# A change to a kernel

A Trainium2 kernel in Tile for eight cores. Each change is traced through the code before it is run; then its result is given, and at the end why.

## The inputs

From the reference program:

~~~python
D_MODEL = 1024
BATCH = 1
SEQ = 512
DEPTH = 2
CHUNK = 64
N_MEM = 256
HEAD_DIM = 64
A_HEADS = 6
A_WIDTH = A_HEADS * HEAD_DIM
A_DECAY_LORA = 32
A_ICLR_LORA = 32
A_VRES_LORA = 32
A_GATE_LORA = 64
A_GN_EPS = 64e-5
A_PROJ = 3 * A_WIDTH + A_DECAY_LORA + A_ICLR_LORA + A_GATE_LORA
B_HEADS = 6
B_WIDTH = B_HEADS * HEAD_DIM
B_PREV_CHUNKS = 8
B_BAND = (B_PREV_CHUNKS + 1) * CHUNK
REL_MAX = 256
N_REL = CHUNK - 1 + REL_MAX + 1
C_GROUPS = 4
C_GROUP_DIM = 64
C_WIDTH = C_GROUPS * C_GROUP_DIM
POOL_WINDOWS = (2, 4, 8, 16)
MIX_WIDTH = A_WIDTH + B_WIDTH + C_WIDTH
IN_PROJ = A_PROJ + 3 * B_WIDTH + C_WIDTH
X_HEADS = 4
X_HEAD_DIM = D_MODEL // X_HEADS
D_FF = 2816
RMS_EPS = 1e-6
NEG_INF = -1e30
kernel_name = "hybrid_rwkv7_chunkattn_pool_macaron"
~~~

The reference program's inputs, by name, type and shape, before any split over the cores:

~~~text
x: bfloat16 [1, 512, 1024]
mem: bfloat16 [1, 256, 1024]
norm_ffn1: bfloat16 [2, 1024]
ffn1_wi: bfloat16 [2, 1024, 5632]
ffn1_wo: bfloat16 [2, 2816, 1024]
norm_mix: bfloat16 [2, 1024]
w_in: bfloat16 [2, 1024, 2688]
w_out: bfloat16 [2, 1024, 1024]
a_mu: bfloat16 [2, 1280]
a_w0: bfloat16 [2, 384]
a_w_up: bfloat16 [2, 32, 384]
a_a0: bfloat16 [2, 384]
a_a_up: bfloat16 [2, 32, 384]
a_g_up: bfloat16 [2, 64, 384]
a_k_k: bfloat16 [2, 384]
a_k_a: bfloat16 [2, 384]
a_r_k: bfloat16 [2, 6, 64]
a_gn_g: bfloat16 [2, 384]
a_gn_b: bfloat16 [2, 384]
a_v0: bfloat16 [1, 384]
a_v_down: bfloat16 [1, 384, 32]
a_v_up: bfloat16 [1, 32, 384]
b_q_gain: bfloat16 [2, 64]
b_k_gain: bfloat16 [2, 64]
b_rel_bias: bfloat16 [2, 6, 320]
c_pool_w: bfloat16 [2, 4, 64, 64]
c_pool_scale: bfloat16 [2, 256]
norm_cross: bfloat16 [2, 1024]
norm_mem: bfloat16 [2, 1024]
x_wq: bfloat16 [2, 1024, 1024]
x_wkv: bfloat16 [2, 1024, 2048]
x_wo: bfloat16 [2, 1024, 1024]
x_q_gain: bfloat16 [2, 256]
x_k_gain: bfloat16 [2, 256]
norm_ffn2: bfloat16 [2, 1024]
ffn2_wi: bfloat16 [2, 1024, 5632]
ffn2_wo: bfloat16 [2, 2816, 1024]
~~~

## The kernel

This version passes the check below. Parts that the changes do not touch are left out, as marked.

~~~python
import numpy as np
import ml_dtypes
import concourse.bass as bass
from concourse import mybir
from concourse.kernels.custom_comms import mesh
BF = mybir.dt.bfloat16
H = mybir.dt.float16
FR = mybir.dt.float32r
F32 = mybir.dt.float32
I32 = mybir.dt.int32
ALU = mybir.AluOpType
ACT = mybir.ActivationFunctionType
AX = mybir.AxisListType.X
G8 = [list(range(8))]
W8 = ("core_a", "core_b", "hbm")
L, D, T, DFF = 2, 1024, 512, 2816
HT = 256
FS = DFF // 8
FJ = [(0, 128), (128, 128), (256, 96)]
EPS = 1e-6
GN_EPS = 64e-5
EM = float(np.exp(-0.5))
CS = 2.0 ** -5
def input_shard_spec():
    return {
        "ffn1_wo": (None, None, W8),
        "ffn2_wo": (None, None, W8),
        "w_out": (None, None, W8),
        "x_wo": (None, None, W8),
        "norm_mix": (None, W8),
        "norm_cross": (None, W8),
        "norm_ffn2": (None, W8),
        "x_wq": (None, None, ("core_a", "core_b")),
    }
# ... lines 35 to 57 left out
def _bands():
    i = np.arange(128)
    p, f = i[:, None], i[None, :]
    out = np.zeros((2, 128, 6, 128), np.float32)
    for c, wins in enumerate(((2, 4), (8, 16))):
        for g, win in enumerate(wins):
            inw = (p <= f) & (p > f - win)
            cnt = np.minimum(f + 1, win).astype(np.float32)
            out[c, :, 3 * g + 0] = inw / cnt - (p == f)
            out[c, :, 3 * g + 1] = inw / float(win) - (p == f)
            out[c, :, 3 * g + 2] = ((p - 128) > (f - win)) / float(win)
    return out.reshape(2, 128, 768).astype(np.float16)
def _relsel():
    x = np.arange(640)
    idx = np.clip(511 - x, -63, 256) + 63
    j = np.zeros((384, 640), np.float32)
    j[idx, x] = 1.0
    return j.astype(ml_dtypes.bfloat16)
def kernel(tc, ins, outs):
    nc = tc.nc
    V, S, G, PE, SY = nc.vector, nc.scalar, nc.gpsimd, nc.tensor, nc.sync
    pid = nc.s_assert_within(SY.snap(SY.partition_id()), 0, 7, skip_runtime_bounds_check_because='core index is in 0..7')
    s6 = nc.s_assert_within(SY.snap((pid + 2) >> 3), 0, 1, skip_runtime_bounds_check_because='core index is in 0..7')
    s7 = nc.s_assert_within(SY.snap((pid + 1) >> 3), 0, 1, skip_runtime_bounds_check_because='core index is in 0..7')
    hd = nc.s_assert_within(SY.snap(pid - s6 - s7), 0, 5, skip_runtime_bounds_check_because='core index is in 0..7')
    vcol = nc.s_assert_within(SY.snap(pid * 64 + s6 * 1280 + s7 * 64), 0, 2688 - 64 - 768, skip_runtime_bounds_check_because='core index is in 0..7')
    acol = nc.s_assert_within(SY.snap(pid * 64 + s6 * 64 + s7 * 64), 0, 2688 - 64 - 2048, skip_runtime_bounds_check_because='core index is in 0..7')
    cn, carr = _consts()
    cdram = nc.inline_tensor(carr, name="k_consts")
# ... lines 87 to 97 left out
    erev = nc.dram_tensor("k_erev", [L, 640], BF)
    import contextlib
    es = contextlib.ExitStack()
    with es:
        S.preload_act_table_set("exp_and_others")
# ... lines 103 to 111 left out
        def P(shape, dt, tag):
            return cp.tile(shape, dt, name=tag, tag=tag)
        ONE = set("mvg mvT mvd mdv nhd fsg oxb oot xsq xpr nst nhf nhl xqT nsq mk2 mt1 mav mkr fth mkn mbo myc mpts selL".split())
        def W(shape, dt, tag):
            return (w1 if tag in ONE else wk).tile(shape, dt, name=tag, tag=tag)
        def W3(shape, tag):
            return w3.tile(shape, FR, name=tag, tag=tag)
        def RX(shape, tag, dt=H):
            return rx.tile(shape, dt, name=tag, tag="rx")
        def W1(shape, tag, dt=H, name=None):
            return w1.tile(shape, dt, name=name or tag, tag=tag)
        def ps(pool, shape, dt=F32, tag="t"):
            return pool.tile(shape, dt, name=f"ps_{tag}", tag=tag)
        def acc():
            return ps(pacc, [128, 512], F32, "acc")
        def sm(shape=(128, 512), dt=F32):
            t = ps(psm, [128, 512] if dt == F32 else [128, 1024], dt, "sm" if dt == F32 else "sm")
            return t
        def rw():
            return ps(prw, [128, 512], F32, "rw")
        NF = cn.index("tot") + 1
# ... lines 133 to 140 left out
        CR = {n: conr[:, i * 128:(i + 1) * 128] for i, n in enumerate(cn[:NF])}
        C = {n: con[:, i * 128:(i + 1) * 128] for i, n in enumerate(cn[NF:])}
# ... lines 143 to 158 left out
        def wtile(key, shape):
            nm = key[0].replace("ffn1", "ffn").replace("ffn2", "ffn")
            pool, tag = (wp, nm) if nm in ("ffn_wi", "ffn_wo") else \
                (cp, nm)
            wt[key] = pool.tile(shape, BF, name="w_" + "_".join(map(str, key)), tag="w_" + tag)
            return wt[key]
        def q(fn):
            pend.append(fn)
        def dma(out, in_):
            return SY.dma_start(out=out, in_=in_)
        def load_wi(l, nm):
            t = wtile((nm + "_wi", l), [128, 8, 2 * FS])
            src = ins[nm + "_wi"][l].rearrange("(k p) f -> p k f", p=128)
            for k in range(0, 8, 4):
                for c in (0, 1):
                    q(lambda k=k, c=c: dma(t[:, k:k + 4, c * FS:(c + 1) * FS],
                                           src[:, k:k + 4, bass.ds(pid * FS + c * DFF, FS)]))
        def load_wo(l, nm):
            t = wtile((nm + "_wo", l), [128, 8, 3, 128])
            src = ins[nm + "_wo"][l].rearrange("(r h) c -> r (h c)", h=FS)
            for z in (0, 4):
                q(lambda z=z: dma(t[:, z:z + 4, 0:2, :].rearrange("p r j c -> p r (j c)"),
                                  src[z:z + 4, 0:256 * 128].rearrange("r (p x) -> p r x", x=256)))
            q(lambda: dma(t[0:96, :, 2, :], src[:, 256 * 128:].rearrange("r (p x) -> p r x", x=128)))
        def load_mix(l):
            t = wtile(("win", l), [128, 8, 512])
            src = ins["w_in"][l].rearrange("(k p) f -> p k f", p=128)
            cols = [(0, 64 * pid, 64), (64, 64 * pid + 384, 64),
                    (128, vcol + 768, 64), (192, 1152, 128),
                    (320, 64 * pid + 1280, 64), (384, 64 * pid + 1664, 64),
                    (448, acol + 2048, 64)]
            for o, c, n in cols:
                if isinstance(c, int):
                    q(lambda o=o, c=c, n=n: dma(t[:, :, o:o + n], src[:, :, c:c + n]))
                else:
                    q(lambda o=o, c=c, n=n: dma(t[:, :, o:o + n], src[:, :, bass.ds(c, n)]))
        def load_wout(l):
            t = wtile(("wout", l), [128, 8, 128])
            s = ins["w_out"][l]
            q(lambda: dma(t[0:64, 0:6, :], s[0:384].rearrange("(h p) c -> p h c", p=64)))
            q(lambda: dma(t[64:128, 0:6, :], s[384:768].rearrange("(h p) c -> p h c", p=64)))
            q(lambda: dma(t[:, 6:8, :], s[768:1024].rearrange("(h p) c -> p h c", p=128)))
        def load_kv(l):
            t = wtile(("xk", l), [128, 8, 256])
            src = ins["x_wkv"][l].rearrange("(k p) f -> p k f", p=128)
            q(lambda: dma(t[:], src[:, :, bass.ds((pid >> 1) * 256, 256)]))
            t2 = wtile(("xv", l), [128, 8, 128])
            q(lambda: dma(t2[:], src[:, :, bass.ds(pid * 128 + 1024, 128)]))
            t3 = wtile(("xo", l), [128, 8, 128])
            q(lambda: dma(t3[:], ins["x_wo"][l].rearrange("(k p) c -> p k c", p=128)))
        def load_q(l):
            t = wtile(("xq", l), [128, 8, 256])
            q(lambda: dma(t[:], ins["x_wq"][l].rearrange("(k p) c -> p k c", p=128)))
        plan = {}
        def place(keys):
            n = len(keys)
            for z, fn in enumerate(pend):
                plan.setdefault(keys[z * n // len(pend)], []).append(fn)
            pend.clear()
        def flush():
            for fn in pend:
                fn()
            pend.clear()
        def pump(key, inst):
            for fn in plan.pop(key, []):
                d = fn()
                tc.add_manual_dep(d.ins, inst.ins.name,
                                  mybir.DependencyInfo(mybir.DependencyClass.Sync, mybir.DependencyReason.DATA),
                                  reason="pace")
        SY.dma_start(out=grow[0:2, :], in_=ins["norm_ffn1"][:, bass.ds(pid * 128, 128)])
# ... lines 229 to 239 left out
        NV = 320 + 128 + 6 * 64 + 128
        NR = NV + 640
        row = cp.tile([2, NR], BF, name="row", tag="memT")
        def rowload(o, n, src):
            SY.dma_start(out=row[:, o:o + n], in_=src)
# ... lines 245 to 294 left out
        relj = cp.tile([128, 3, 640], BF, name="relj", tag="w_xq")
        dma(relj[:], rdram.rearrange("(k p) c -> p k c", p=128))
        memt = []
        def load_mem(t):
            if t == 0:
                memt.append(RX([128, 2, 1024], "memin", BF))
            return dma(memt[0][:, t, :], ins["mem"][0, t * 128:(t + 1) * 128, :])
        load_mix(0)
        q(lambda: dma(bands[:], bdram[bass.ds(s7, 1), :, :].rearrange("o p c -> (o p) c")))
        place([("in", 0, "ffn1", h, j) for h in range(2) for j in range(3)])
        for t in range(2):
            q(lambda t=t: load_mem(t))
        load_kv(0)
        load_wout(0)
        place([("pr", 0, 0, t) for t in range(2)] + [("lp", 0, 0, t) for t in range(2)])
        for l in range(L):
            load_wi(l, "ffn2")
            load_wo(l, "ffn2")
            load_q(l)
            place([("neu", l, 0, v) for v in range(5)] + [("pr", l, 1, t) for t in range(2)])
            if l == 0:
                load_mix(1)
                place([("neu", 0, 1, v) for v in range(5)])
                load_kv(1)
                load_wout(1)
                place([("x", 0, 0), ("x", 0, 1)])
                load_wi(1, "ffn1")
                place([("in", 0, "ffn2", 1, 2)])
                load_wo(1, "ffn1")
                place([("out", 0, "ffn2", 1)])
        gps = sm(dt=BF)
        PE.transpose(gps[:, 0:32], grow[0:32, :], ident[0:32, 0:32])
        gcol = P([128, 32], F32, "gcol")
        V.tensor_copy(out=gcol[:], in_=gps[:, 0:32])
        xr = [P([128, HT], F32, f"xr{h}") for h in range(2)]
        Sx = [P([128, HT], F32, f"Sx{h}") for h in range(2)]
        sinv = [P([128, 2], F32, f"sinv{h}") for h in range(2)]
        meaner = P([8, 2], FR, "meaner")
        V.tensor_scalar(out=meaner[:], in0=onesR[0:8, 0:2].bitcast(F32), scalar1=1.0 / D, scalar2=None, op0=ALU.mult)
        isel = P([128, 128], BF, "isel")
        V.tensor_scalar(out=isel[:], in0=ident, scalar1=seln[:, 0:1], scalar2=None, op0=ALU.mult)
        vb = {}
        def prep_params(l):
            sl = W([2, 128], BF, "selL")
            V.tensor_copy(out=sl[:], in_=ident[0:2, l:l + 1].to_broadcast([2, 128]))
            t = W1([128, NR], "A4", BF, "vbt")
            tk = P([128, 704], BF, f"vb{l}")
            o = 0
            while o < NR:
                n = min(512, NR - o)
                p = sm()
                PE.matmul(p[:, 0:n], lhsT=sl[:], rhs=row[:, o:o + n], start=True, stop=True)
                S.copy(out=t[:, o:o + n], in_=p[:, 0:n])
                o += n
                yield 0.5
            V.tensor_copy(out=tk[:, 0:320], in_=t[:, 0:320])
            V.tensor_copy(out=tk[:, 320:704], in_=t[:, 448:832])
            d = {"mu": tk[:, 0:320]}
            V.tensor_scalar(out=tk[:, 128:192], in0=t[:, 128:192], scalar1=seln[:, 0:1], scalar2=None, op0=ALU.mult)
            o = 448
            for nm in ("kk", "ka", "rk", "gng", "gnb", "v0"):
                d[nm] = tk[:, o - 128:o - 64]
                o += 64
            gk = P([128, 64], F32, f"gk{l}")
            V.scalar_tensor_tensor(out=gk[:], in0=t[:, o:o + 64], scalar=8.0, in1=t[:, o + 64:o + 128],
                                   op0=ALU.mult, op1=ALU.mult)
            d["gk"] = gk
            o += 128
            pwh = P([128, 128], H, f"pwh{l}")
            V.scalar_tensor_tensor(out=pwh[:], in0=pwa[:, l, :], scalar=seln[:, 1:2], in1=t[:, o:o + 128],
                                   op0=ALU.mult, op1=ALU.mult)
            pwb[l] = pwh
            o += 128
            gx = P([128, 256], F32, f"gx{l}")
            V.scalar_tensor_tensor(out=gx[:], in0=t[:, o:o + 256], scalar=16.0, in1=t[:, o + 256:o + 512],
                                   op0=ALU.mult, op1=ALU.mult)
            d["gx"] = gx
            hk = P([128, 64], BF, f"hk{l}")
            V.tensor_scalar(out=hk[:], in0=d["ka"], scalar1=0.5, scalar2=None, op0=ALU.mult)
            ok = P([128, 64], F32, f"ok{l}")
            V.tensor_scalar(out=ok[:], in0=d["ka"], scalar1=-0.5, scalar2=1.0, op0=ALU.mult, op1=ALU.add)
            d["hk"], d["ok"] = hk, ok
            b = P([128, 192], BF, f"bib{l}")
            V.memset(b[:], 0.0)
            V.tensor_copy(out=b[0:1, 0:128], in_=t[0:1, 320:448])
            V.tensor_scalar(out=upb[l][64:128, 128:192], in0=upb[l][64:128, 128:192], scalar1=0.5, scalar2=None,
                            op0=ALU.mult)
            V.tensor_copy(out=b[64:128, 128:192], in_=upb[l][64:128, 128:192])
            bib[l] = b
            rp = sm(dt=BF)
            PE.transpose(rp[:, 0:3], relc[:, l, :], ident[0:3, 0:3])
            rT = W([128, 4], BF, "relT")
            V.tensor_copy(out=rT[:, 0:3], in_=rp[:, 0:3])
            ev = W1([1, 640], "pm0", BF, "erv")
            for o, n in ((0, 320), (320, 320)):
                p = sm()
                for k in range(3):
                    PE.matmul(p[0:1, 0:n], lhsT=rT[:, k:k + 1], rhs=relj[:, k, o:o + n],
                              start=(k == 0), stop=(k == 2))
                V.tensor_copy(out=ev[0:1, o:o + n], in_=p[0:1, 0:n])
                yield 1.0
            SY.dma_start(out=erev[l:l + 1, :], in_=ev[:])
            ms = P([128, 512], BF, f"mst{l}")
            e0 = erev[l:l + 1, 0:512]
            G.memset(ms[64:128, 448:512], -1e30)
            SY.dma_start(out=ms[0:64, :], in_=bass.AP(e0.tensor, e0.offset, [[1, 64], [1, 512]]))
            SY.dma_start(out=ms[64:128, 0:448], in_=bass.AP(e0.tensor, e0.offset + 64, [[1, 64], [1, 448]]))
            d["mst"] = ms
            vb[l] = d
        kvx, flags = {}, set()
        stts = []
        for l in range(L):
            stts.append(None)
        def need(flag):
            while flag not in flags:
                yield None
        def exchange(out, in_, pat="R p f -> S p R f", stream=None, rearrange=False):
            f = mesh.tile_mesh_alltoall_device if rearrange else mesh.tile_mesh_allgather_device
            f(tc, out, in_, pat, replica_groups=G8, stream=stream)
        def rsq_ops(x, n, tag, np_=128, dst=None):
            out = x if dst is None else dst
            y = wk.tile([np_, n], F32, name="rsqy", tag="rsqy" + tag)
            t = wk.tile([np_, n], F32, name="rsqt", tag="rsqt" + tag)
            ops = [lambda: V.tensor_scalar(out=y[:].bitcast(I32), in0=x.bitcast(I32), scalar1=-0.5,
                                           scalar2=1597463007.0, op0=ALU.mult, op1=ALU.add)]
            for it in range(2):
                dst = out if it == 1 else y[:]
                ops.append(lambda: V.tensor_tensor(out=t[:], in0=y[:], in1=y[:], op=ALU.mult))
                ops.append(lambda: V.scalar_tensor_tensor(out=t[:], in0=t[:], scalar=-0.5, in1=x,
                                                          op0=ALU.mult, op1=ALU.mult))
                ops.append(lambda dst=dst: V.scalar_tensor_tensor(out=dst, in0=t[:], scalar=1.5, in1=y[:],
                                                                  op0=ALU.add, op1=ALU.mult))
            return ops
        def weave(a, b):
            for z in range(max(len(a), len(b))):
                if z < len(a):
                    a[z]()
                if z < len(b):
                    b[z]()
        def rsq(x, n, tag, np_=128):
            weave(rsq_ops(x, n, tag, np_), [])
        def spread(col, scalar2=None):
            dgt = W([128, 2, 128], FR, "ndg")
            V.tensor_scalar(out=dgt[:, 0, :], in0=ident, scalar1=col[:, 0:1], scalar2=None, op0=ALU.mult)
            S.activation(out=dgt[:, 1, :], in_=ident, func=ACT.Copy, scale=col[:, 1:2])
            rs = sm()
            PE.matmul(rs[:, 0:HT], lhsT=onesR, rhs=dgt[:].rearrange("p a b -> p (a b)"), start=True, stop=True)
            return rs
        def first_norm(h):
            v = W([128, 2], F32, "nxs")
            xb = xin[h]
            xs = RX([128, 2, 1024], f"xs{h}", H)
            for t in range(2):
                S.activation(out=xs[:, t, :], in_=xb[:, t, :], func=ACT.Square, accum_out=v[:, t:t + 1])
            V.tensor_scalar(out=v[:], in0=v[:], scalar1=1.0 / D, scalar2=EPS, op0=ALU.mult, op1=ALU.add)
            r = W([128, 2], F32, "nr_")
            weave(rsq_ops(v[:], 2, "n", dst=r[:]), [])
            V.tensor_scalar(out=xs[:, 0, :], in0=xb[:, 0, :], scalar1=r[:, 0:1], scalar2=None, op0=ALU.mult)
            S.activation(out=xs[:, 1, :], in_=xb[:, 1, :], func=ACT.Copy, scale=r[:, 1:2])
            ht = RX([128, 8, HT], "ht")
            for z in range(2):
                p = sm(dt=H)
                for t in range(2):
                    for k in range(4):
                        PE.transpose(p[:, k * HT + t * 128:k * HT + (t + 1) * 128],
                                     xs[:, t, (4 * z + k) * 128:(4 * z + k + 1) * 128], identH)
                if z == 0:
                    for k in range(4):
                        S.activation(out=ht[:, k, :], in_=p[:, k * HT:(k + 1) * HT], func=ACT.Copy,
                                     scale=gcol[:, 24 + k:25 + k])
                else:
                    V.tensor_tensor(out=ht[:, 4:8, :], in0=p[:].rearrange("p (k t) -> p k t", k=4),
                                    in1=gcol[:, 28:32].unsqueeze(2).to_broadcast([128, 4, HT]), op=ALU.mult)
            yield 3.0
            V.scalar_tensor_tensor(out=sinv[h][:], in0=v[:], scalar=1.0 / CS, in1=r[:], op0=ALU.mult, op1=ALU.mult)
            xp = sm(dt=BF)
            for t in range(2):
                PE.transpose(xp[:, t * 128:(t + 1) * 128], xown[:, 2 * h + t, :], ident)
            V.tensor_copy(out=xr[h][:], in_=xp[:, 0:HT])
            rs = spread(r)
            S.activation(out=Sx[h][:], in_=rs[:, 0:HT], func=ACT.Copy, scale=CS)
            return ht
        def norm_send(h, gi, kind):
            with tc.high_priority():
                hn = W([128, HT], H, "nhn")
                V.scalar_tensor_tensor(out=hn[:], in0=xr[h][:], scalar=gcol[:, gi:gi + 1], in1=Sx[h][:],
                                       op0=ALU.mult, op1=ALU.mult)
                if kind == "cross":
                    hd4 = W([128, 8, 128], H, "mE")
                    V.tensor_copy(out=hd4[:].rearrange("p (a b) f -> p a (b f)", a=4),
                                  in_=hn[:].unsqueeze(1).to_broadcast([128, 4, HT]))
                    ht = RX([128, 8, 128], "xht")
                    exchange(ht[:], hd4[:], "R p S f -> S p R f", stream=f"s{h}", rearrange=True)
                else:
                    ht = RX([128, 8, HT], "ht")
                    exchange(ht[:], hn[:], stream=f"s{h}")
                sq = W([128, HT], FR, "mbkt")
                S.activation(out=sq[:], in_=xr[h][:], func=ACT.Square)
                p = sm()
                PE.matmul(p[0:1, 0:HT], lhsT=onesR[:, 0:1], rhs=sq[:], start=True, stop=True)
                st = W([1, HT], FR, "nst")
                V.tensor_copy(out=st[:], in_=p[0:1, 0:HT])
                st8 = W([8, HT], FR, "nst8")
                exchange(st8[:], st[:], "R p f -> S (R p) f", stream=f"n{h}")
            yield 1.0
            with tc.high_priority():
                if kind == "lo":
                    hf = W([128, HT], F32, "fth")
                    V.scalar_tensor_tensor(out=hf[:], in0=xr[h][:], scalar=gcol[:, gi:gi + 1], in1=Sx[h][:],
                                           op0=ALU.mult, op1=ALU.mult)
                    hl = W([128, HT], H, "nhl")
                    V.tensor_tensor(out=hl[:], in0=hf[:], in1=hn[:], op=ALU.subtract)
                    htl = RX([128, 8, HT], "htl")
                    exchange(htl[:], hl[:], stream=f"l{h}")
            yield 3.0
            with tc.high_priority():
                pc = sm()
                for t in range(2):
                    PE.matmul(pc[:, 2 * t:2 * t + 2], lhsT=st8[:, t * 128:(t + 1) * 128], rhs=meaner[:], start=True, stop=True)
                v = W([128, 2], F32, "nxs")
                V.tensor_scalar(out=v[:], in0=pc[:, 0:4:2], scalar1=EPS, scalar2=None, op0=ALU.add)
                r = W([128, 2], F32, "nr_")
                weave(rsq_ops(v[:], 2, "n", dst=r[:]), [])
                f = W([128, 2], F32, "nf_")
                V.tensor_tensor(out=f[:], in0=r[:], in1=sinv[h][:], op=ALU.mult)
                if kind == "cross":
                    fe = W([128, 4], F32, "nfe")
                    V.tensor_tensor(out=fe[:, 0:2], in0=f[:], in1=seln[:, 2:4], op=ALU.mult)
                    V.tensor_tensor(out=fe[:, 2:3], in0=fe[:, 0:1], in1=fe[:, 1:2], op=ALU.add)
                    V.tensor_tensor(out=fe[:, 3:4], in0=fe[:, 2:3], in1=fe[:, 2:3], op=ALU.mult)
                    V.reciprocal(out=fe[:, 0:1], in_=fe[:, 3:4])
                    V.tensor_scalar(out=fe[:, 0:1], in0=fe[:, 0:1], scalar1=256 * EPS, scalar2=None, op0=ALU.mult)
                    return ht, fe
                if kind != "ffn":
                    return ht, (htl if kind == "lo" else None), f
                rs = spread(f)
                F = W([128, HT], F32, "nF")
                S.copy(out=F[:], in_=rs[:, 0:HT])
                V.scalar_tensor_tensor(out=sinv[h][:], in0=v[:], scalar=1.0 / CS, in1=r[:], op0=ALU.mult, op1=ALU.mult)
                V.scalar_tensor_tensor(out=Sx[h][:], in0=Sx[h][:], scalar=CS, in1=F[:], op0=ALU.mult, op1=ALU.mult)
            return ht, F
        def ffn_in(l, nm, h, ht, F):
            w = wt[(nm + "_wi", l)]
            hid = [RX([128, 8, HT], f"hid{j}") for j in range(3)]
            for j, (o, n) in enumerate(FJ):
                cs = slice(j, 256, 2) if j < 2 else slice(256, FS)
                pgu = acc()
                pg, pu = pgu[:, 0:HT], pgu[:, HT:2 * HT]
                for k in range(8):
                    PE.matmul(pg[0:n, 0:HT], lhsT=w[:, k, 0:FS][:, cs], rhs=ht[:, k, :], start=(k == 0), stop=(k == 7))
                for k in range(8):
                    PE.matmul(pu[0:n, 0:HT], lhsT=w[:, k, FS:2 * FS][:, cs], rhs=ht[:, k, :],
                              start=(k == 0), stop=(k == 7))
                if F is not None:
                    gt = W([128, HT], F32, "fgt")
                    V.tensor_tensor(out=gt[0:n], in0=pg[0:n, 0:HT], in1=F[0:n], op=ALU.mult)
                    gv = gt[0:n]
                else:
                    gv = pg[0:n, 0:HT]
                th = W([128, HT], F32, "fth")
                a = S.activation(out=th[0:n], in_=gv, func=ACT.Tanh, scale=0.5)
                sg = gt if F is not None else W([128, HT], F32, "fgt")
                V.scalar_tensor_tensor(out=sg[0:n], in0=th[0:n], scalar=1.0, in1=gv, op0=ALU.add, op1=ALU.mult)
                hh = W([128, HT], H, f"fhh{j}")
                V.scalar_tensor_tensor(out=hh[0:n], in0=sg[0:n], scalar=0.5 if F is None else 0.5 / CS,
                                       in1=pu[0:n, 0:HT], op0=ALU.mult, op1=ALU.mult)
                exchange(hid[j][0:n], hh[0:n, :], stream=f"h{j}{h}")
                pump(("in", l, nm, h, j), a)
                yield 1.9
            yield 3.0
            return hid
        def ffn_out(l, nm, h, hid, F):
            w = wt[(nm + "_wo", l)]
            po = acc()
            i = 0
            for j, (o, n) in enumerate(FJ):
                for r in range(8):
                    PE.matmul(po[:, 0:HT], lhsT=w[0:n, r, j, :], rhs=hid[j][0:n, r, :],
                              start=(i == 0), stop=(i == 23))
                    i += 1
            if F is None:
                a = V.scalar_tensor_tensor(out=xr[h][:], in0=po[:, 0:HT], scalar=0.5, in1=xr[h][:],
                                           op0=ALU.mult, op1=ALU.add)
            else:
                tp = W([128, HT], F32, "fgt")
                V.scalar_tensor_tensor(out=tp[:], in0=po[:, 0:HT], scalar=0.5 * CS, in1=F[:],
                                       op0=ALU.mult, op1=ALU.mult)
                a = V.tensor_tensor(out=xr[h][:], in0=tp[:], in1=xr[h][:], op=ALU.add)
            pump(("out", l, nm, h), a)
            yield 1.2
        mtl = []
        def mem_setup():
# ... lines 587 to 599 left out
            for z in range(4):
# ... lines 601 to 605 left out
                for l in range(L):
                    gc = gcol[:, 8 + 8 * l + 2 * z:10 + 8 * l + 2 * z]
                    if l == 0:
                        V.tensor_tensor(out=mtl[l][:, 2 * z:2 * z + 2, :],
                                        in0=p[:, 0:512].rearrange("p (k t) -> p k t", k=2),
                                        in1=gc.unsqueeze(2).to_broadcast([128, 2, HT]), op=ALU.mult)
                    else:
                        for k in range(2):
                            S.activation(out=mtl[l][:, 2 * z + k, :], in_=p[:, k * HT:(k + 1) * HT], func=ACT.Copy,
                                         scale=gc[:, k:k + 1])
                yield 1.0
        def mem_layer(l):
            mt = mtl[l]
            kf = w1.tile([128, 2, 256], FR, name="kf", tag="kf")
            vt = w1.tile([128, 256], H, name="vt", tag="vt")
# ... lines 621 to 627 left out
            for t in range(2):
# ... lines 629 to 632 left out
                sc = w1.tile([128, 256], BF, name="ksc", tag="ksc")
# ... lines 634 to 659 left out
        def cross(l, h, hf):
            ht, fe = hf
            while l not in kvx:
                yield None
            kT, vp = kvx[l]
            pq = acc()
            wq = wt[("xq", l)]
            for dt_ in range(2):
                for k in range(8):
                    PE.matmul(pq[:, dt_ * 128:(dt_ + 1) * 128], lhsT=wq[:, k, dt_ * 128:(dt_ + 1) * 128],
                              rhs=ht[:, k, :], start=(k == 0), stop=(k == 7))
            qT = W([128, 2, 128], FR, "mbkt")
            V.tensor_copy(out=qT[:], in_=pq[:, 0:256].rearrange("p (a b) -> p a b", a=2))
            sq = W([128, 2, 128], FR, "mdg")
            S.activation(out=sq[:], in_=pq[:, 0:256].rearrange("p (a b) -> p a b", a=2), func=ACT.Square)
            yield 2.2
            pss = sm()
            psc = sm()
            for dt_ in range(2):
                PE.matmul(psc[:, 0:256], lhsT=qT[:, dt_, :], rhs=kT[:, dt_, :], start=(dt_ == 0), stop=(dt_ == 1))
            for dt_ in range(2):
                PE.matmul(pss[:, 0:2], lhsT=sq[:, dt_, :], rhs=onesR[:, 0:2], start=(dt_ == 0), stop=(dt_ == 1))
            st = W([128, 4], F32, "xst")
            V.tensor_tensor(out=st[:, 0:1], in0=pss[:, 0:1], in1=fe[:, 0:1], op=ALU.add)
            rsq(st[:, 0:1], 1, "1")
            V.reduce_max(out=st[:, 1:2], in_=psc[:, 0:256], axis=AX)
            V.scalar_tensor_tensor(out=st[:, 2:3], in0=st[:, 1:2], scalar=-1.0, in1=st[:, 0:1],
                                   op0=ALU.mult, op1=ALU.mult)
            ex = W([128, 256], F32, "mbk")
            S.activation(out=ex[:], in_=psc[:, 0:256], func=ACT.Exp, scale=st[:, 0:1], bias=st[:, 2:3],
                         accum_out=st[:, 3:4])
            rd = W([128, 1], F32, "xrd")
            V.reciprocal(out=rd[:], in_=st[:, 3:4])
            pr = W([128, 256], H, "mlo")
            V.tensor_scalar(out=pr[:], in0=ex[:], scalar1=rd[:], scalar2=None, op0=ALU.mult)
            yield 3.0
            pt = sm(dt=H)
            for t in range(2):
                PE.transpose(pt[:, t * 128:(t + 1) * 128], pr[:, t * 128:(t + 1) * 128], identH)
            pT = W([128, 2, 128], H, "mpl")
            V.tensor_copy(out=pT[:], in_=pt[:, 0:256].rearrange("p (a b) -> p a b", a=2))
            pa = RX([128, 8, 2, 128], "xpa")
            exchange(pa[:].rearrange("p r a b -> p r (a b)"), pT[:].rearrange("p a b -> p (a b)"), stream=f"s{h}")
            yield 4.0
            po = acc()
            pav = pa[:].rearrange("p (h j) m t -> p h m j t", j=2)
            i = 0
            for hh in range(4):
                for t in range(2):
                    PE.matmul(po[:, 0:HT].rearrange("p (j t) -> p j t", j=2), lhsT=vp[:, 2 * hh + t, :],
                              rhs=pav[:, hh, t], start=(i == 0), stop=(i == 7))
                    i += 1
            a = V.tensor_tensor(out=xr[h][:], in0=po[:, 0:HT], in1=xr[h][:], op=ALU.add)
            pump(("x", l, h), a)
            yield 1.2
# ... lines 715 to 722 left out
        def bc(ap, n):
            return ap.unsqueeze(1).to_broadcast([128, n, ap.shape[-1]])
        def mixer(l, h, ht):
# ... lines 726 to 738 left out
            for t in range(2):
# ... lines 740 to 742 left out
                for k in range(8):
                    PE.matmul(pp[:], lhsT=ht[:, k, t * 128:(t + 1) * 128], rhs=w[:, k, :],
                              start=(k == 0), stop=(k == 7))
                if htl is not None:
                    for k in range(8):
                        PE.matmul(pp[:, 320:448], lhsT=htl[:, k, t * 128:(t + 1) * 128], rhs=w[:, k, 320:448],
                                  start=False, stop=(k == 7), skip_group_check=True)
                pm = stt["pm"][i]
                V.scalar_tensor_tensor(out=pm[:], in0=pp[:, 0:320], scalar=fc[:, t:t + 1], in1=d["mu"],
# ... lines 752 to 754 left out
            for t in range(2):
# ... lines 756 to 759 left out
                if i > 0:
                    PE.matmul(psh[:, 0:320], lhsT=CR["carry"], rhs=stt["pm"][i - 1][:], start=False, stop=True)
                S.activation(out=pr[:, t, :], in_=pp[:, 0:320], func=ACT.Copy, scale=fc[:, t:t + 1])
                a = V.tensor_tensor(out=pr[:, t, :], in0=pr[:, t, :].bitcast(F32), in1=psh[:, 0:320], op=ALU.add)
# ... lines 764 to 776 left out
            def att_qk(t):
                S.activation(out=qk[t][:, 0, :], in_=qk[t][:, 0, :], func=ACT.Copy,
                             scale=nr[:, 2 + 2 * t:3 + 2 * t])
                V.scalar_tensor_tensor(out=qk[t][:, 1, :], in0=qk[t][:, 1, :], scalar=nr[:, 3 + 2 * t:4 + 2 * t],
                                       in1=d["gk"][:], op0=ALU.mult, op1=ALU.mult)
            def att_tr(t):
                i = 2 * h + t
                tp = sm()
                PE.transpose(tp[0:64, 0:128], qk[t][:, 0, :], ident32)
                PE.transpose(tp[0:64, 128:256], qk[t][:, 1, :], ident32)
                S.copy(out=qTs[:, t, :], in_=tp[0:64, 0:128])
                S.copy(out=kT[:, i * 128:(i + 1) * 128], in_=tp[0:64, 128:256])
            def att_score(t):
                i = 2 * h + t
                nk = (i + 1) * 128
                sp = rw()
                PE.matmul(sp[:, 0:nk], lhsT=qTs[:, t, :], rhs=kT[:, 0:nk], start=True, stop=False)
                PE.matmul(sp[:, 0:nk], lhsT=C["anti"], rhs=d["mst"][:, 384 - 128 * i:512], start=False, stop=True)
                ax = W([128, 2], F32, "max_")
                V.tensor_reduce(out=ax[:, 0:1], in_=sp[:, 0:nk], axis=AX, op=ALU.max, negate=True)
                pe_ = W([128, 512], H, "mpe")
                S.activation(out=pe_[:, 0:nk], in_=sp[:, 0:nk], func=ACT.Exp, bias=ax[:, 0:1],
                             accum_out=ax[:, 1:2])
                return ax, pe_
# ... lines 801 to 851 left out
            for t in range(2):
                o = t * 192
                PE.matmul(zz[:, o:o + 192], lhsT=lo[:, t * 128:(t + 1) * 128], rhs=upb[l], start=True, stop=False)
                PE.matmul(zz[:, o:o + 192], lhsT=ones, rhs=bib[l][:], start=False, stop=True)
            zv = zz[:, 0:384].rearrange("p (a b) -> p a b", a=2)
            tz = W([128, 2, 128], F32, "mtz")
# ... lines 858 to 868 left out
            E = W([128, 2, 4, 64], F32, "mE")
# ... lines 870 to 887 left out
            weave(rsq_ops(nr[:], 6, "q"), [
                lambda: V.tensor_tensor(out=t1[:], in0=tz[:, :, 64:128], in1=bc(d["hk"][:], 2), op=ALU.mult),
                lambda: V.tensor_tensor(out=t2[:], in0=rr, in1=bc(d["rk"], 2), op=ALU.mult),
                lambda: V.tensor_tensor(out=t1[:], in0=t1[:], in1=bc(d["ok"][:], 2), op=ALU.add),
                lambda: V.tensor_tensor(out=rt[:], in0=rr, in1=E[:, :, 0, :], op=ALU.mult),
                lambda: V.tensor_tensor(out=bk[:, :, 1, :], in0=t1[:], in1=kk_, op=ALU.mult),
                lambda: V.tensor_tensor(out=t2[:], in0=t2[:], in1=bk[:, :, 1, :], op=ALU.mult),
                lambda: V.tensor_tensor(out=bkt[:, :, 1, :], in0=bk[:, :, 1, :], in1=En[:], op=ALU.mult),
            ])
            kn = W([128, 2, 64], F32, "mkn")
            V.tensor_tensor(out=kn[:], in0=kr[:], in1=nr[:, 0:2].unsqueeze(2).to_broadcast([128, 2, 64]), op=ALU.mult)
            X = W([128, 2, 128], FR, "mX")
# ... lines 900 to 921 left out
                S.copy(out=ts[:], in_=tp[0:64, 0:512])
                tT.append(ts)
            yield 1.0
            mk = stt["mask"]
            NM = W([128, 2, 2, 256], FR, "mNM")
            Lp = W3([128, 2, 2, 128], "mL")
            for t in range(2):
                p1 = sm()
                PE.matmul(p1[:, 0:256], lhsT=tT[t][:, 256:384], rhs=tT[t][:, 0:256], start=True, stop=True)
                PE.matmul(p1[:, 256:512], lhsT=tT[t][:, 384:512], rhs=tT[t][:, 0:256], start=True, stop=True)
                V.tensor_tensor(out=NM[:, t], in0=p1[:].rearrange("p (a b) -> p a b", a=2),
                                in1=bc(mk, 2), op=ALU.mult)
                p2 = sm()
                PE.matmul(p2[:, 0:128], lhsT=tT[t][:, 0:128], rhs=tT[t][:, 256:384], start=True, stop=True)
                a = V.tensor_tensor(out=Lp[:, t, 0, :], in0=p2[:, 0:128], in1=C["mL"], op=ALU.mult)
                pump(("lp", l, h, t), a)
            yield 1.5
            if l == 0:
                V.tensor_copy(out=vfirst[h][:], in_=vv)
            else:
                vg = sm()
                for t in range(2):
                    for r in range(8):
                        PE.matmul(vg[:, t * 64:(t + 1) * 64], lhsT=vda[:, r, t * 128:(t + 1) * 128], rhs=vup[:],
                                  start=(r == 0), stop=(r == 7))
                vgs = W([128, 2, 64], F32, "mvg")
                V.tensor_tensor(out=vgs[:], in0=vg[:, 0:128].rearrange("p (a b) -> p a b", a=2),
                                in1=bc(d["v0"], 2), op=ALU.add)
                S.activation(out=vgs[:], in_=vgs[:], func=ACT.Tanh, scale=0.5)
                dv = W([128, 2, 64], F32, "mdv")
                V.tensor_tensor(out=dv[:], in0=vfirst[h][:], in1=vv, op=ALU.subtract)
                V.scalar_tensor_tensor(out=dv[:], in0=vgs[:], scalar=1.0, in1=dv[:], op0=ALU.add, op1=ALU.mult)
                vn = W([128, 2, 64], FR, "mvn")
                V.scalar_tensor_tensor(out=vn[:], in0=dv[:], scalar=0.5, in1=vv, op0=ALU.mult, op1=ALU.add)
                vv = vn[:]
            pmv = sm()
            for t in range(2):
                PE.matmul(pmv[:, t * 64:(t + 1) * 64], lhsT=NM[:, t, 1, 0:128], rhs=vv[:, t, :], start=True, stop=True)
            V.tensor_copy(out=X[:, :, 64:128], in_=pmv[:, 0:128].rearrange("p (a b) -> p a b", a=2))
            Lc = [Lp[:, t, 0, :] for t in range(2)]
            LTc = [NM[:, t, 0, 0:128] for t in range(2)]
            px = rw()
            att = attention()
            PE.matmul(px[:, 0:256], lhsT=identR, rhs=X[:].rearrange("p a b -> p (a b)"), start=True, stop=True)
            if h == 1:
                yield from need(("kT", l))
            for lev in range(6):
                if lev < 5:
                    pl = sm()
                    plv = pl[:].rearrange("p (a c b) -> p a c b", a=2, c=2)
                    for t in range(2):
                        PE.matmul(plv[:, t, 0], lhsT=LTc[t], rhs=Lc[t], start=True, stop=True)
                    for t in range(2):
                        PE.matmul(plv[:, t, 1], lhsT=Lc[t], rhs=LTc[t], start=True, stop=True)
                    Ln = W3([128, 2, 2, 128], "mL")
                    S.copy(out=Ln[:, :, 0], in_=plv[:, :, 0])
                    a = V.tensor_copy(out=Ln[:, :, 1], in_=plv[:, :, 1])
                    pump(("neu", l, h, lev), a)
                for t in range(2):
                    PE.matmul(px[:, t * 128:t * 128 + 128], lhsT=LTc[t], rhs=X[:, t, :], start=False, stop=True,
                              skip_group_check=True)
                Xn = W([128, 2, 128], FR, "mX")
                S.copy(out=Xn[:], in_=px[:, 0:256].rearrange("p (a b) -> p a b", a=2))
                X = Xn
                if lev < 5:
                    Lc = [Ln[:, t, 0, :] for t in range(2)]
                    LTc = [Ln[:, t, 1, :] for t in range(2)]
                next(att, None)
                yield 1.5
            for _ in att:
                pass
            pq = sm()
            for t in range(2):
                o = t * 128
                PE.matmul(pq[0:64, o:o + 128], lhsT=X[:, t, 0:64], rhs=NM[:, t, 0, 128:256], start=True, stop=False)
                PE.matmul(pq[0:64, o:o + 128], lhsT=identR[0:64, 0:64], rhs=tT[t][:, 128:256], start=False, stop=True)
                PE.matmul(pq[0:64, 256 + o:256 + o + 128], lhsT=X[:, t, 0:64], rhs=bkb[:, t, 0], start=True, stop=False)
                PE.matmul(pq[0:64, 256 + o:256 + o + 128], lhsT=istackR, rhs=dg[:, t], start=False, stop=True)
            Qm = Qmh[h]
            QG = W([64, 256], FR, "mQG")
            S.copy(out=QG[:], in_=pq[0:64, 256:512])
            for c in range(2):
                S.copy(out=Qm[:, :, c, 64 * c:64 * c + 64],
                       in_=pq[0:64, 0:256].rearrange("p (t c b) -> p t c b", t=2, c=2)[:, :, c, :])
            yield 1.0
            if h == 1:
                yield from need(("scan", l))
            pys = []
            for t in range(2):
                yo = px[:, 256 + 64 * t:320 + 64 * t]
                pys.append(yo)
                for c in range(2):
                    ci = 4 * h + 2 * t + c
                    pS = sm()
                    PE.matmul(pS[0:64, 0:64], lhsT=bkb[:, t, 0, c, :], rhs=X[:, t, 64:128], start=True, stop=False)
                    PE.matmul(pS[0:64, 0:64], lhsT=bkb[:, t, 1, c, :], rhs=vv[:, t, :], start=False, stop=(ci == 0))
                    if ci > 0:
                        PE.matmul(pS[0:64, 0:64], lhsT=QG[:, t * 128 + c * 64:t * 128 + c * 64 + 64],
                                  rhs=Sst[:, ci % 3, :], start=False, stop=True)
                    V.tensor_copy(out=Sst[:, (ci + 1) % 3, :], in_=pS[0:64, 0:64])
                    yield 0.5
                PE.matmul(yo, lhsT=NM[:, t, 0, 128:256], rhs=X[:, t, 64:128], start=True, stop=False)
                PE.matmul(yo, lhsT=NM[:, t, 1, 128:256], rhs=vv[:, t, :], start=False, stop=False)
                for c in range(2):
                    ci = 4 * h + 2 * t + c
                    if ci == 0:
                        continue
                    PE.matmul(yo, lhsT=Qm[:, t, c, :], rhs=Sst[:, ci % 3, :], start=False, stop=(c == 1))
            if h == 0:
                flags.add(("scan", l))
            yield 0.5
            mn = W([128, 2], F32, "mmn")
            vr = W([128, 2], F32, "mvr")
            yc = W([128, 2, 64], F32, "myc")
            y2 = W([128, 64], BF, "mk2")
            bo = W([128, 2, 64], F32, "mbo")
            V.reduce_sum(out=bn[:], in_=t2[:], axis=AX)
            for t in range(2):
                S.activation(out=yc[:, t, :], in_=pys[t], func=ACT.Copy, accum_out=mn[:, t:t + 1])
            V.tensor_scalar(out=mn[:], in0=mn[:], scalar1=-1.0 / 64, scalar2=None, op0=ALU.mult)
            for t in range(2):
                S.activation(out=y2[:], in_=yc[:, t, :], func=ACT.Square, bias=mn[:, t:t + 1],
                             accum_out=vr[:, t:t + 1])
            V.tensor_scalar(out=vr[:], in0=vr[:], scalar1=1.0 / 64, scalar2=GN_EPS, op0=ALU.mult, op1=ALU.add)
            weave(rsq_ops(vr[:], 2, "n"), [
                lambda: V.tensor_tensor(out=bo[:], in0=vv, in1=bn[:].unsqueeze(2).to_broadcast([128, 2, 64]),
                                        op=ALU.mult),
                lambda: V.tensor_tensor(out=bo[:], in0=bo[:], in1=bc(d["gnb"], 2), op=ALU.add),
                lambda: V.tensor_tensor(out=bo[:], in0=bo[:], in1=gS[:], op=ALU.mult),
                lambda: V.tensor_tensor(out=gS[:], in0=gS[:], in1=bc(d["gng"], 2), op=ALU.mult),
            ])
            for t in range(2):
                V.tensor_scalar(out=yc[:, t, :], in0=yc[:, t, :], scalar1=mn[:, t:t + 1], scalar2=vr[:, t:t + 1],
                                op0=ALU.add, op1=ALU.mult)
            V.tensor_tensor(out=yc[:], in0=yc[:], in1=gS[:], op=ALU.mult)
            V.tensor_tensor(out=yab[:, :, 0:64], in0=yc[:], in1=bo[:], op=ALU.add)
            yield 3.0
            pp2 = sm()
            for t in range(2):
                i = 2 * h + t
                for g in range(2):
                    o = pp2[64 * g:64 * g + 64, t * 128:(t + 1) * 128]
                    bo_ = 3 * g + (0 if i == 0 else 1)
                    PE.matmul(o, lhsT=vraw[:, i, 64 * g:64 * g + 64], rhs=bands[:, bo_ * 128:(bo_ + 1) * 128],
                              start=True, stop=(i == 0))
                    if i > 0:
                        PE.matmul(o, lhsT=vraw[:, i - 1, 64 * g:64 * g + 64],
                                  rhs=bands[:, (3 * g + 2) * 128:(3 * g + 3) * 128], start=False, stop=True)
            pl_ = W([128, 256], H, "mpl")
            S.copy(out=pl_[:], in_=pp2[:, 0:256])
            pyT = sm()
            for t in range(2):
                o = t * 128
                PE.matmul(pyT[:, o:o + 128], lhsT=yab[:, t, :], rhs=isel[:], start=True, stop=False)
                PE.matmul(pyT[:, o:o + 128], lhsT=pwb[l][:], rhs=pl_[:, o:o + 128], start=False, stop=True)
            yT = W([128, 256], H, "myT")
            S.copy(out=yT[:], in_=pyT[:, 0:256])
            ya = RX([128, 8, HT], "mya")
            exchange(ya[:], yT[:], stream=f"y{h}")
            yield 4.0
            pz = acc()
            for r in range(8):
                PE.matmul(pz[:, 0:HT], lhsT=wt[("wout", l)][:, r, :], rhs=ya[:, r, :], start=(r == 0), stop=(r == 7))
            V.tensor_tensor(out=xr[h][:], in0=pz[:, 0:HT], in1=xr[h][:], op=ALU.add)
            yield 1.2
        mask = con[:, (cn.index("mLT") - NF) * 128:(cn.index("mLT") - NF + 2) * 128]
        def background():
            for l in range(L):
                yield from prep_params(l)
                flags.add(("par", l))
            yield from need(("inp", 0))
            yield from mem_setup()
            yield from mem_layer(0)
            yield from need(("ffn1", 1))
            yield from mem_layer(1)
        def half(h):
            ht = yield from first_norm(h)
            F = None
            for l in range(L):
                hid = yield from ffn_in(l, "ffn1", h, ht, F)
                if h == 1:
                    flags.add(("ffn1", l))
                yield from ffn_out(l, "ffn1", h, hid, F)
                mh = yield from norm_send(h, 2 + l, "lo" if l == 0 else "mix")
                yield from need(("par", l))
                if h == 0:
                    stts[l] = {"vraw": w1.tile([128, 4, 128], H, name="vraw", tag="vraw"),
                               "kT": w1.tile([64, 512], F32, name="akT", tag="akT"),
                               "pm": [w1.tile([128, 320], FR, name=f"pm{z}", tag=f"pm{z}") for z in range(4)],
                               "mask": mask}
                yield from mixer(l, h, mh)
                xh = yield from norm_send(h, 4 + l, "cross")
                yield from cross(l, h, xh)
                fh, F = yield from norm_send(h, 6 + l, "ffn")
                hid = yield from ffn_in(l, "ffn2", h, fh, F)
                yield from ffn_out(l, "ffn2", h, hid, F)
                if l + 1 < L:
                    ht, F = yield from norm_send(h, l + 1, "ffn")
            yield from store(h)
        def store(h):
            xb = W([128, HT], BF, "mpl")
            V.tensor_copy(out=xb[:], in_=xr[h][:])
            p = sm(dt=BF)
            for t in range(2):
                PE.transpose(p[:, t * 128:(t + 1) * 128], xb[:, t * 128:(t + 1) * 128], ident)
            ot = W([128, 256], BF, "myT")
            S.copy(out=ot[:], in_=p[:, 0:256])
            oa = RX([128, 8, 2, 128], "ooa", BF)
            exchange(oa[:].rearrange("p r t f -> p r (t f)"), ot[:], stream=f"s{h}")
            yield 4.0
            for t in range(2):
                SY.dma_start(out=outs[0][0, h * 256 + t * 128:h * 256 + (t + 1) * 128, :].rearrange(
                    "p (r f) -> p r f", r=8), in_=oa[:, :, t, :])
        ET = mybir.EngineType
        if True:
            live = [[0.0, half(0)], [5.0, half(1)], [14.0, background()]]
            while live:
                cur = min(live, key=lambda x: x[0])
                try:
                    c = next(cur[1])
                except StopIteration:
                    live.remove(cur)
                    continue
                if c is None:
                    cur[0] = min([x[0] for x in live if x is not cur]) + 0.01
                else:
                    cur[0] += c
        assert not plan, list(plan)
~~~

## The check

Each version is built for the chip and then run in the instruction-level simulator with its race detector on. The run must end, and the outputs must be finite and agree with the reference within bounds. A version can fail by a data race, a semaphore race, a deadlock, NaN or inf, wrong values, a read of memory that it has not written, or a refusal by the build. The simulator fills memory that was never written with NaN and refuses most reads of bytes that still belong to an earlier tile. Tile gives a tile its slot at its first write; tiles of one tag take their slots in the order in which the code first writes them, while other ready work may be reordered; a deadlock over slots is found when the kernel is built. The race detector takes semaphore waits and drains, with what follows from them, as order. Queue order serves between TensorE's matmuls and transposes, except in the row-tile case below; on another engine it does not order a compute instruction's write after an earlier compute instruction's read, whatever the distance. It also counts as data races, when nothing orders them, two engines on one PSUM bank and 32-partition quadrant, reads included; two matmuls from different row tiles of one tiling mode into one bank and quadrant; and two Pool instructions in which different Q7 cores both read or both write the same 16 partitions, the cores being counted from each operand's start partition. A wait on an engine's compute instruction covers its earlier compute instructions. Most reads of SBUF or PSUM bytes last written under another tensor's name are refused, padding included.

## Change 1, to the kernel above

~~~diff
--- before.py
+++ after.py
@@ -402,6 +402,7 @@
             d["mst"] = ms
             vb[l] = d
         kvx, flags = {}, set()
+        urgent = [False, False, False]
         stts = []
         for l in range(L):
             stts.append(None)
@@ -1029,6 +1030,7 @@
                     PE.matmul(yo, lhsT=Qm[:, t, c, :], rhs=Sst[:, ci % 3, :], start=False, stop=(c == 1))
             if h == 0:
                 flags.add(("scan", l))
+            urgent[h] = True
             yield 0.5
             mn = W([128, 2], F32, "mmn")
             vr = W([128, 2], F32, "mvr")
@@ -1112,6 +1114,7 @@
                 yield from mixer(l, h, mh)
                 xh = yield from norm_send(h, 4 + l, "cross")
                 yield from cross(l, h, xh)
+                urgent[h] = False
                 fh, F = yield from norm_send(h, 6 + l, "ffn")
                 hid = yield from ffn_in(l, "ffn2", h, fh, F)
                 yield from ffn_out(l, "ffn2", h, hid, F)
@@ -1132,18 +1135,17 @@
             for t in range(2):
                 SY.dma_start(out=outs[0][0, h * 256 + t * 128:h * 256 + (t + 1) * 128, :].rearrange(
                     "p (r f) -> p r f", r=8), in_=oa[:, :, t, :])
-        ET = mybir.EngineType
-        if True:
-            live = [[0.0, half(0)], [5.0, half(1)], [14.0, background()]]
-            while live:
-                cur = min(live, key=lambda x: x[0])
-                try:
+        live = [[0.0, half(0), 0], [5.0, half(1), 1], [14.0, background(), 2]]
+        while live:
+            cur = min(live, key=lambda x: x[0])
+            try:
+                with tc.high_priority() if urgent[cur[2]] else contextlib.nullcontext():
                     c = next(cur[1])
-                except StopIteration:
-                    live.remove(cur)
-                    continue
-                if c is None:
-                    cur[0] = min([x[0] for x in live if x is not cur]) + 0.01
-                else:
-                    cur[0] += c
+            except StopIteration:
+                live.remove(cur)
+                continue
+            if c is None:
+                cur[0] = min([x[0] for x in live if x is not cur]) + 0.01
+            else:
+                cur[0] += c
         assert not plan, list(plan)
~~~

### Trace

1. Hunks in order.
   - Hunk 1 adds `urgent = [False, False, False]`, a Python list.
   - Hunk 2 adds `urgent[h] = True` in `mixer`, after the scan and before `yield 0.5`.
   - Hunk 3 adds `urgent[h] = False` in `half`, after `cross`.
   - Hunk 4 drops `ET` and `if True:`, gives each `live` entry a third element, and wraps `next(cur[1])` in `tc.high_priority()` or `contextlib.nullcontext()`.
   - No shape, tag, slot count, bank, operand or instruction is altered. Only the priority of some traced instructions changes.

2. Python of hunk 4. `contextlib` is bound by `import contextlib` earlier in `kernel`, before the loop. The conditional expression after `with` is legal. `cur[2]` is 0, 1 or 2, and `urgent` has three entries. The key still reads `x[0]`. `live.remove(cur)` compares lists that hold distinct generators, so it removes the right one. No printed line uses `ET` apart from its definition. The left-out lines cannot be checked for it.

3. Does the trace order change? The start times 0.0, 5.0 and 14.0 stay, and so does every yielded value. `cur[0] += c` and the `None` branch are unchanged. First trips: half 0 at 0.0 runs to `yield 3.0` in `first_norm`, then 3.0 is less than 5.0 and it runs again, as before. The order in which instructions and tiles are traced is therefore identical. `plan` is consumed at the same keys, so `assert not plan` is unaffected.

4. Does StopIteration escape wrongly through the `with`? It is raised inside the block when a generator ends. Background has `urgent[2]` False always, so it passes through `nullcontext`, which does not suppress it. A half ends after `store`. Its flag was cleared after `cross` of l=1, and the chunks after that are entered with the flag False, so a null context is used there as well. The priority context never sees StopIteration. Inner ends, such as `mixer` returning into `yield from`, stay inside the generator.

5. Can the contexts leave in the wrong order? `norm_send` opens `with tc.high_priority():` three times. Its `yield 1.0` and `yield 3.0` stand between the blocks, and its returns lie inside the last block or right after it. So each inner context opens and closes within a single `next`, and the outer one closes after it. No context of one half stays open while the other half runs. Nesting itself is new: `norm_send(h, 4 + l, "cross")` now runs with an outer context. Its inside is library code that is not printed, and nothing printed forbids nesting.

6. Which instructions become urgent? For half 0 at l=0, `urgent[0] = True` is set in a chunk entered with a null context, so the chunk beginning at `mn = W(...)` is the first urgent one. The span then covers group norm, pooling, `exchange(ya...)`, the `wout` matmuls, `norm_send` cross and `cross`. After `yield 1.2` of `cross`, the next chunk is entered urgent, clears the flag and runs into the ffn `norm_send` up to its first yield. At l=1 the same repeats. The middle of `mixer`, with the scan, is never urgent for its own half.

7. Could a lifted instruction overtake in PSUM and damage an accumulation? The candidate is `px`. `yo` for t=1 starts with `start=True`, which clears the bits of the whole bank, so it must not come before t=0's last matmul, which reads `Sst`. Those matmuls are traced before `urgent[h] = True` takes effect, so their relative priority is unchanged. Urgent groups: `pyT` runs t=0 (start, stop), then t=1 (start, stop) in one bank; `pp2` opens groups at column halves 0 and 64; `pq` in `cross` opens dt 0, then dt 1. All instructions in such a tile carry the same lift, and same-bank TensorE instructions keep their queue order. `pss` and `psc` are separate tiles and so separate banks, as the Trainium skill's PSUM page says of 2 KiB banks. Their groups cannot clear each other's bits.

8. Does overtaking break a data dependency? Example: the urgent `S.activation(out=yc[:, t, :], in_=pys[t]...)` reads `px`, written by the non-urgent matmuls on `yo`. It is a read-after-write on a tracked tile and waits whatever its priority. The urgent update `V.tensor_tensor(out=xr[h][:], in0=pz...)` comes after the older reads of `xr[h]` by the same recorded history. `gS`, `bn`, `t2` and `yab` are handled alike. Cross-half sharing on persistent tiles: `vraw[:, i - 1, ...]` at h=1, t=0 reads slot 1, written by half 0 in earlier traced code. That again is a tracked write-to-read edge.

9. Can slots lock up? Tags such as `mpl`, `mbkt`, `mE`, `rx`, `sm` and `acc` are shared by urgent and ordinary work. Take the ONE tags `mbo` and `myc`: half 1's tile in that pool needs half 0's released. Tiles of one tag are first written in code order, so an urgent later tile cannot take a slot from an ordinary earlier one. Consider the earliest unscheduled instruction in trace order. All its producers come earlier and are done. The slot it needs is held only by tiles older in its tag. The unchanged trace order already completes with these slot counts, so those older tiles' accessors are likely all earlier, and then scheduled. It can then proceed, whichever later work ran first. A cycle from priority alone is unlikely.

10. Paced DMAs: `pump(("x", l, h), a)` now runs urgent. For ("x",0,0) it carries the three loads of `load_kv(1)`; for ("x",0,1), the three of `load_wout(1)`. Each has a manual Sync edge to the `xr` update `a`, already traced. `w_xk` of layer 1 reuses the slot of layer 0, whose readers are in `mem_layer(0)`. `while l not in kvx: yield None` ties `cross` to the trace of `mem_layer`, partly left out. The slot release covers its readers, and an earlier position on the SP queue cannot make the DMA precede its waits.

11. Exchanges: `ya` on `y{h}` and `pa` on `s{h}` are now urgent. On `s{h}` the order is the cross `norm_send` exchange of `hd4`, made from `hn`, then `pa`, then the next hn. Each depends on the previous through `ht`, `pT` or `xr[h]`, so priority cannot swap them. All cores run one program with one schedule, so pairing across cores stays equal. Streams `s0` and `s1` are distinct names. The helper's inside is not printed.

12. Values: arithmetic, operands and accumulation order are unchanged. No new first reader of unwritten bytes appears. SBUF and PSUM space is unchanged, since tags and counts are.

13. Weighing: no fault follows from any step. The riskiest new behaviour is the lifted work sharing one-slot tags and PSUM tags with ordinary work of the other half. The line that closes it is the unchanged `cur = min(live, key=lambda x: x[0])`, which keeps the trace order, together with code-order first writes per tag. Remaining doubt lies in nested `tc.high_priority()`, unseen uses of `ET`, and exchange internals. The forecast is a pass.

Verdict before the run: it passes the check (chance of passing: 88 in 100).

### Result

The version passed the check.

## Why change 1 passed

A near version read memory that it had not written, or went out of bounds:

~~~text
concourse.bass_interp.WorkerFailure: Worker process crashed during simulation: 1 (exit code 1), 2 (exit code 1), 3 (exit code 1), 4 (exit code 1), 5 (exit code 1), 6 (exit code 1), 7 (exit code 1)
Worker 1 raised RuntimeError: Attempt to read data for sbuf tensor w_win_0_196 (id: 26) accessed memory that's partially uninitialized
(The other workers' errors are in this exception's `raised`, and on stderr.)
~~~

From that version to this one:

~~~diff
--- before.py
+++ after.py
@@ -403,4 +403,5 @@
             vb[l] = d
         kvx, flags = {}, set()
+        urgent = [False, False, False]
         stts = []
         for l in range(L):
@@ -1030,4 +1031,5 @@
             if h == 0:
                 flags.add(("scan", l))
+            urgent[h] = True
             yield 0.5
             mn = W([128, 2], F32, "mmn")
@@ -1113,4 +1115,5 @@
                 xh = yield from norm_send(h, 4 + l, "cross")
                 yield from cross(l, h, xh)
+                urgent[h] = False
                 fh, F = yield from norm_send(h, 6 + l, "ffn")
                 hid = yield from ffn_in(l, "ffn2", h, fh, F)
@@ -1133,17 +1136,16 @@
                 SY.dma_start(out=outs[0][0, h * 256 + t * 128:h * 256 + (t + 1) * 128, :].rearrange(
                     "p (r f) -> p r f", r=8), in_=oa[:, :, t, :])
-        ET = mybir.EngineType
-        if True:
-            live = [[0.0, half(0)], [22.0, half(1)], [14.0, background()]]
-            while live:
-                cur = min(live, key=lambda x: x[0])
-                try:
+        live = [[0.0, half(0), 0], [5.0, half(1), 1], [14.0, background(), 2]]
+        while live:
+            cur = min(live, key=lambda x: x[0])
+            try:
+                with tc.high_priority() if urgent[cur[2]] else contextlib.nullcontext():
                     c = next(cur[1])
-                except StopIteration:
-                    live.remove(cur)
-                    continue
-                if c is None:
-                    cur[0] = min([x[0] for x in live if x is not cur]) + 0.01
-                else:
-                    cur[0] += c
+            except StopIteration:
+                live.remove(cur)
+                continue
+            if c is None:
+                cur[0] = min([x[0] for x in live if x is not cur]) + 0.01
+            else:
+                cur[0] += c
         assert not plan, list(plan)
~~~

The delicate point is trace order, set by `live = [[0.0, half(0), 0], [5.0, half(1), 1], [14.0, background(), 2]]`. `load_mix(0)` queues seven loads, and the line after it queues one for `bands`. `place` spreads the eight over six `("in", 0, "ffn1", h, j)` keys. The loads of columns 320, 384 and 448 of `w_win_0` and the `bands` load fall on h = 1 keys.

Half 0 yields 3.0, 1.9 three times, 3.0, 1.2, 1.0 and 3.0, reaching 16.9. It then waits for `("par", 0)`, set when background runs at 18.0, and enters `mixer` at 18.01. With half 1 at 5.0, its three pumps are traced at 8.0, 9.9 and 11.8, so every load precedes the matmuls that read `w[:, k, :]`.

In the near version half 1 starts at 22.0. Half 0 can trace those matmuls first, with columns 320 to 511 not yet written in the trace. No read-after-write edge can then exist, which fits the message's "partially uninitialized" on `w_win_0_196`. The reading instruction is likely a `pp` matmul, since the message names none.

The rule, from the library's tracing of tile access history, is that a read depends only on writes traced before it. `tc.high_priority()` changes priority and leaves that order alone. The near version differs from the kernel at the top, which passes without `urgent`, only in 22.0 for 5.0, so the start time alone makes the fault. A version with `urgent` and 22.0 together is not run.

On a chip. No chip run of this version is shown, and a pass in the simulator leaves that open.

The trace in hindsight. The forecast was right. Step 3 decided it: start times and yields are unchanged, so the trace order and the keys of `plan` are too. It never followed the `load_mix(0)` loads to their reader, and step 13 ranked slot sharing above them.

Step 7 is false in "pp2 opens groups at column halves 0 and 64": `pp2[64 * g:64 * g + 64, t * 128:(t + 1) * 128]` starts at partitions 0 and 64 and columns 0 and 128.

Step 10 rested on unprinted pool sizes for its reuse of the `w_xk` slot, step 11 on the unprinted exchange helper. The pass settles, for the build and simulator, the nested `tc.high_priority()`, unseen uses of `ET` and the exchange internals.

To carry over. When a change rewrites a loop that interleaves generators, compute the time at which each key that issues a weight load is traced and compare it with the first reader's. A priority context alone leaves that order unchanged.
